# A change to a kernel

A Trainium2 kernel in raw Bass. Each change is traced through the code before it is run; then its result is given, and at the end why.

## The inputs

From the reference program:

~~~python
D_MODEL = 1024
BATCH = 1
SEQ = 1024
DEPTH = 1
N_MIXERS = 3
NORM_EPS = 1e-6
POOL_WINDOWS = (2, 4, 8, 16)
POOL_GROUPS = len(POOL_WINDOWS)
POOL_CH = D_MODEL // POOL_GROUPS
SCONV_WIDTH = 3
SSM_EXPAND = 2
SSM_D_INNER = SSM_EXPAND * D_MODEL
SSM_HEAD_DIM = 64
SSM_HEADS = SSM_D_INNER // SSM_HEAD_DIM
SSM_GROUPS = 4
SSM_STATE = 128
SSM_CONV_WIDTH = 4
SSM_CHUNK = 128
SSM_CONV_DIM = SSM_D_INNER + 2 * SSM_GROUPS * SSM_STATE
SSM_IN_DIM = SSM_D_INNER + SSM_CONV_DIM + SSM_HEADS
MOE_GROUPS = 4
MOE_EXPERTS_PER_GROUP = 8
MOE_EXPERTS = MOE_GROUPS * MOE_EXPERTS_PER_GROUP
MOE_TOP_K = 2
MOE_D_FF = 512
MOE_BLOCK = 128
N_POOL_LAYERS = len(range(0, DEPTH, N_MIXERS))
N_SCONV_LAYERS = len(range(1, DEPTH, N_MIXERS))
N_SSM_LAYERS = len(range(2, DEPTH, N_MIXERS))
kernel_name = "hybrid_pool_conv_ssd_hmoe"
_drawn_inputs = setup_inputs
def setup_inputs(seed: int = 0) -> dict:
    key = jax.random.key(seed)
    ks = jax.random.split(key, 24)
    f32 = jnp.float32
    d = D_MODEL
    def nrm(k, shape, fan_in):
        return jax.random.normal(k, shape, f32) * (fan_in ** -0.5)
    def gain(k, shape):
        return 1.0 + 0.05 * jax.random.normal(k, shape, f32)
    dt0 = jnp.exp(jax.random.uniform(ks[13], (N_SSM_LAYERS, SSM_HEADS), f32)
                  * (np.log(0.1) - np.log(0.001)) + np.log(0.001))
    dt_bias = dt0 + jnp.log(-jnp.expm1(-dt0))
    a_log = jnp.log(jax.random.uniform(ks[14], (N_SSM_LAYERS, SSM_HEADS), f32, 1.0, 16.0))
    return {
        "x": jax.random.normal(ks[0], (BATCH, SEQ, d), f32),
        "norm_mix": gain(ks[1], (DEPTH, d)),
        "norm_ffn": gain(ks[2], (DEPTH, d)),
        "norm_final": gain(ks[3], (d,)),
        "pool_w": nrm(ks[4], (N_POOL_LAYERS, POOL_GROUPS, POOL_CH, POOL_CH), POOL_CH),
        "pool_scale": gain(ks[5], (N_POOL_LAYERS, d)),
        "sconv_in_w": nrm(ks[6], (N_SCONV_LAYERS, d, 3 * d), d),
        "sconv_taps": nrm(ks[7], (N_SCONV_LAYERS, SCONV_WIDTH, d), SCONV_WIDTH),
        "sconv_out_w": nrm(ks[8], (N_SCONV_LAYERS, d, d), d),
        "ssm_in_w": nrm(ks[9], (N_SSM_LAYERS, d, SSM_IN_DIM), d),
        "ssm_conv_w": nrm(ks[10], (N_SSM_LAYERS, SSM_CONV_WIDTH, SSM_CONV_DIM), SSM_CONV_WIDTH),
        "ssm_conv_b": 0.01 * jax.random.normal(ks[11], (N_SSM_LAYERS, SSM_CONV_DIM), f32),
        "ssm_dt_bias": dt_bias,
        "ssm_a_log": a_log,
        "ssm_d": gain(ks[12], (N_SSM_LAYERS, SSM_HEADS)),
        "ssm_norm_w": gain(ks[15], (N_SSM_LAYERS, SSM_D_INNER)),
        "ssm_out_w": nrm(ks[16], (N_SSM_LAYERS, SSM_D_INNER, d), SSM_D_INNER),
        "router_group_w": nrm(ks[17], (DEPTH, d, MOE_GROUPS), d),
        "router_group_b": 0.01 * jax.random.normal(ks[18], (DEPTH, MOE_GROUPS), f32),
        "router_expert_w": nrm(ks[19], (DEPTH, d, MOE_EXPERTS), d),
        "router_expert_b": 0.01 * jax.random.normal(ks[20], (DEPTH, MOE_EXPERTS), f32),
        "expert_w_gu": nrm(ks[21], (DEPTH, MOE_EXPERTS, d, 2 * MOE_D_FF), d),
        "expert_w_down": nrm(ks[22], (DEPTH, MOE_EXPERTS, MOE_D_FF, d), MOE_D_FF),
    }
def setup_inputs(seed=0):
    import zlib
    import numpy as np
    out = dict(_drawn_inputs(seed))
    spreads = {}
    factors = {'router_group_b': 3.305, 'router_expert_b': 4.576}
    for name, (base, spread) in spreads.items():
        noise = np.random.default_rng([zlib.crc32(name.encode()), seed]).standard_normal(out[name].shape)
        drawn = base * np.exp(spread * noise) if base else spread * noise
        out[name] = __import__('jax').numpy.asarray(drawn.astype(out[name].dtype))
    for name, factor in factors.items():
        out[name] = (out[name] * factor).astype(out[name].dtype)
    return out
~~~

## The kernel

This version passes the check below. Parts that the changes do not touch are left out, as marked.

~~~python
from contextlib import ExitStack
import numpy as np
import concourse.bass as bass
from concourse import mybir
def hybrid_pool_moe(nc, x, norm_mix, norm_ffn, norm_final, pool_w, pool_scale,
                    w_rg, b_rg, w_re, b_re, w_gu, w_down, out):
    f32, f32r, bf16 = mybir.dt.float32, mybir.dt.float32r, mybir.dt.bfloat16
    i32, u32 = mybir.dt.int32, mybir.dt.uint32
    ALU, ACT, AX = mybir.AluOpType, mybir.ActivationFunctionType, mybir.AxisListType.X
    P = 128
    TOKENS, D = x.shape[1], x.shape[2]
    TILES = TOKENS // P
# ... lines 13 to 15 left out
    NG = w_rg.shape[2]
    E = w_re.shape[2]
    NJ = E // NG
    NL = NG + E
    K = 2
    F = w_down.shape[2]
    KD, KF = D // P, F // P
    N = 512
    OVERFLOW = K * TOKENS // P - 1
    BLOCKS = E + OVERFLOW + 1
    FAR = 100000.0
# ... lines 27 to 39 stand in the diff
            return ctx.enter_context(nc.semaphore(name))
        KB = 1024
        ARENA = 204 * KB
        base = (nc.sbuf_base + 31) // 32 * 32
        ctx.enter_context(nc.sbuf_tensor("arena", [P, ARENA // 4], f32))
        def at(name, shape, dt, offset):
            return nc.alloc_sbuf_tensor_at(name, shape, dt, offset=base + offset)
# ... lines 47 to 57 stand in the diff
        hid = at("hid", [P, KF, P], f32, WORK + 18 * KB)
        h_hi = at("h_hi", [P, KF, P], f32r, WORK + 20 * KB)
        h_lo = at("h_lo", [P, KF, P], f32r, WORK + 22 * KB)
        ysb = at("ysb", [P, D], f32, WORK + 24 * KB)
# ... lines 62 to 76 left out
        iota_p = at("iota_p", [P, P], bf16, WORK + 20 * KB)
        iota_b = at("iota_b", [P, BLOCKS], f32, WORK + 20 * KB + 256)
        tile_no = at("tile_no", [P, K * TILES], f32, WORK + 20 * KB + 448)
        part_no = at("part_no", [P, 1], f32, WORK + 20 * KB + 512)
# ... lines 81 to 87 stand in the diff
        band_w = at("band_w", [P, NG, P], f32, RW + 20 * KB)
        halo_w = at("halo_w", [P, NG, HALO], f32, RW + 22 * KB)
        tri_f = at("tri_f", [P, P], f32, RW + 22 * KB + 256)
        nm_rows = at("nm_rows", [KD, P], f32, RW + 22 * KB + 768)
# ... lines 92 to 94 left out
        def room(first, last):
            cursor[0], cursor[1] = first, last
        def tmp(name, shape, dt=f32):
            size = int(np.prod(shape)) * (2 if dt == bf16 else 4)
            here = cursor[0]
            cursor[0] += (size + 31) // 32 * 32
            assert cursor[0] <= cursor[1], name
            return at(name, [P] + list(shape), dt, here)
        KT = K * TILES
# ... lines 104 to 114 stand in the diff
        t64 = [tmp(f"t64_{n}", [TILES, NJ]) for n in range(5)]
        t8 = [tmp(f"t8_{n}", [TILES]) for n in range(8)]
        room(WORK + 20 * KB + 576, WORK + 22 * KB)
        chosen = tmp("chosen", [TILES + 1, E], bf16)
        PAD = E // 2
        run = [tmp(f"run{n}", [PAD + E]) for n in range(2)]
# ... lines 121 to 127 stand in the diff
        k16 = [small(f"k16_{n}", [P, KT], f32) for n in range(4)]
        k16i = [small(f"k16i_{n}", [P, KT], i32) for n in range(2)]
        row16 = small("row16", [P, KT], bf16)
        slot = [small(f"slot{n}", [P, BLOCKS], f32) for n in range(2)]
        ident = small("ident", [P, P], f32)
        logit = small("logit", [P, TILES, NL], f32)
        bias = small("bias", [P, NL], f32)
        ss = small("ss", [P, TILES], f32)
        rs = small("rs", [P, TILES], f32)
        ss2 = small("ss2", [P, TILES], f32)
        rs2 = small("rs2", [P, TILES], f32)
        count0 = small("count0", [P, NG], f32)
        ncount0 = small("ncount0", [P, NG], f32)
# ... lines 141 to 150 stand in the diff
        psum = ctx.enter_context(nc.psum_tensor("psum", [P, 8, N], f32))
        bank = lambda b, n=1: psum[:, b:b + n, :].rearrange("p b n -> p (b n)")
        PT, PY, NXT, LG, MISC, SLOTS = bank(0, 2), bank(2, 2), bank(4, 2), bank(6), bank(7), bank(6)
        GU, Y, XT, HT = bank(0, 2), bank(2, 2), bank(4, 2), bank(6)
# ... lines 155 to 167 left out
        squares = sem("squares")
# ... lines 169 to 175 left out
        res_made = sem("res_made")
        squares2 = sem("squares2")
        nx_made = sem("nx_made")
# ... lines 179 to 185 left out
        e_shift = sem("e_shift")
        e_exp = sem("e_exp")
# ... lines 188 to 204 stand in the diff
        x_split = sem("x_split")
        silu_done = sem("silu_done")
# ... lines 207 to 209 left out
        h_split = sem("h_split")
        y_copied = sem("y_copied")
# ... lines 212 to 221 stand in the diff
        MAIN = E * PER_STEP
        def pair(s, j):
            if isinstance(s, int) and s == 0:
                return j
            if isinstance(s, int) and s == E:
                return PER_STEP * E - (PER_STEP - GU_PAIRS) + (j - GU_PAIRS)
            return s * PER_STEP + (j - (PER_STEP - GU_PAIRS))
        def slot_of(s0, j, ring):
# ... lines 230 to 243 stand in the diff
                with eng.Fori(0, n) as v:
                    body(v)
            return n
        @block.sync
        def _(sp):
            def load_x(i):
                sp.dma_start(res[:, i, :], x_rows[i * P:(i + 1) * P, :]).then_inc(x_in[i], 16)
            load_x(0)
            sp.dma_start(nm_rows[:], norm_mix.rearrange("a (j p) -> (a j) p", p=P)).then_inc(nm_in, 16)
            load_x(1)
            sp.dma_start(pw_in[:], pool_w[0].rearrange("g (j p) d -> p (g j) d", p=P)).then_inc(mix_w_in, 16)
            sp.dma_start(sc_all[:], pool_scale.to_broadcast([P, D])).then_inc(mix_w_in, 16)
            load_x(2)
            sp.dma_start(nf_all[:], norm_ffn.to_broadcast([P, D])).then_inc(nf_in, 16)
            sp.dma_start(wr_g[:], w_rg[0].rearrange("(p k) e -> p (k e)", k=KD)).then_inc(router_w_in, 16)
# ... lines 259 to 264 stand in the diff
                q = slot_of(s0, j, RAW)
                src = gu_rows if j < GU_PAIRS else dn_rows
# ... lines 267 to 276 stand in the diff
            main_steps(sp, step)
            sp.wait_ge(over_made, 1)
            n = sp.value_load(n_over[0:1, 0:1], min_val=0, max_val=OVERFLOW)
            with sp.If(n):
                with sp.Fori(0, n) as v:
                    e = sp.value_load(over_e[0:1, bass.ds(v, 1)], min_val=0, max_val=E - 1)
                    for j in range(PER_STEP):
                        sp.wait_ge(lo_done, v * PER_STEP + (MAIN - PER_STEP + j + 1))
                        src = gu_rows if j < GU_PAIRS else dn_rows
# ... lines 286 to 300 stand in the diff
            chain = [0]
            def link(ins):
                chain[0] += 1
                ins.then_inc(consts, 1)
                pool.wait_ge(consts, chain[0])
# ... lines 306 to 312 left out
            nc.gpsimd.affine_select(out=ident[:], in_=ident[:], compare_op=ALU.not_equal, fill=1.0,
                                    base=0, pattern=[[-1, P]], channel_multiplier=1)
            link(nc.gpsimd.affine_select(out=band_w[:], in_=band_w[:], compare_op=ALU.is_ge, fill=0.0,
                                         base=0, pattern=[[0, NG], [1, P]], channel_multiplier=-1))
            for g, w in enumerate(WINDOWS):
                last = nc.gpsimd.affine_select(out=band_w[:, g, :], in_=band_w[:, g, :],
# ... lines 319 to 321 left out
            for g, w in enumerate(WINDOWS):
                nc.gpsimd.affine_select(out=halo_w[:, g, :], in_=halo_w[:, g, :], compare_op=ALU.is_ge,
                                        fill=0.0, base=w - 1 - P, pattern=[[-1, HALO]],
                                        channel_multiplier=1)
            nc.gpsimd.affine_select(out=tri_f[:], in_=tri_f[:], compare_op=ALU.is_gt, fill=0.0,
                                    base=0, pattern=[[1, P]], channel_multiplier=-1)
            nc.gpsimd.iota(iota_p[:], [[1, P]], base=0, channel_multiplier=0,
# ... lines 329 to 335 stand in the diff
            nc.gpsimd.iota(steps7[:], [[P, OVERFLOW // 2]], base=P, channel_multiplier=0,
                           allow_small_or_imprecise_dtypes=True)
# ... lines 338 to 341 left out
            def store(i):
                pool.wait_ge(nx_made, i + 1)
# ... lines 344 to 347 left out
            for par in range(2):
                pool.wait_ge(nx_stored[par], 16 * (TILES // 2))
# ... lines 350 to 420 stand in the diff
                    act.wait_ge(pooled, i - XS + 2)
                nc.scalar.activation(xs_hi[:, i % XS, :], res[:, i, :], ACT.Identity,
                                     scale=rs[:, i:i + 1]).then_inc(xs_hi_done, 1)
            def split_pooled(i):
                act.wait_ge(pooled, i + 1)
                if i >= 1:
                    act.wait_ge(mixed, i)
                nc.scalar.activation(pt_hi[:].rearrange("p k t -> p (k t)"), PT, ACT.Copy)\
# ... lines 429 to 435 stand in the diff
                    act.wait_ge(logits_done, i - 1)
                nc.scalar.activation(nxT[:, i % 2, :, :].rearrange("p k t -> p (k t)"), NXT, ACT.Copy)\
# ... lines 438 to 443 left out
            nc.scalar.activation(pw_hi[:], pw[:], ACT.Copy).then_inc(pw_hi_done, 1)
# ... lines 445 to 457 left out
            def router_exps():
# ... lines 459 to 461 left out
                nc.scalar.activation(t8[3][:], t8[2][:], ACT.Exp).then_inc(e_exp, 1)
            def split_pair(s, s0, j, use):
                q = slot_of(s0, j, RAW)
                act.wait_ge(raw_in[q], use)
                if not (isinstance(s, int) and pair(s, j) < SPLIT):
# ... lines 467 to 476 stand in the diff
                    .then_inc(x_hi_done, 1)
            def silu_block(s, gu_end):
                act.wait_ge(pair_used, gu_end)
                if not (isinstance(s, int) and s == 0):
                    act.wait_ge(hid_made, s)
                nc.scalar.activation(silu[:], GU[:, 0:F], ACT.Silu).then_inc(silu_done, 1)
            def split_h_block(s, dn_end):
# ... lines 484 to 486 left out
                nc.scalar.activation(h_hi[:].rearrange("p k t -> p (k t)"), HT, ACT.Copy)\
                    .then_inc(h_hi_done, 1)
            def copy_y(s, dn_end):
# ... lines 490 to 502 stand in the diff
                        if s0 < E:
                            split_x_block(s)
                    if s0 == 0 and j == SPLIT:
# ... lines 506 to 512 stand in the diff
            copy_y(E - 1, MAIN)
            act.wait_ge(over_made, 1)
            n = act.value_load(n_over[0:1, 0:1], min_val=0, max_val=OVERFLOW)
            with act.If(n):
# ... lines 517 to 523 stand in the diff
                    split_x_block(v + E)
                    for j in range(GU_PAIRS):
                        over_pair(j)
                    silu_block(v + E, first + GU_PAIRS)
                    split_h_block(v + E, first)
# ... lines 529 to 545 stand in the diff
            def link(ins):
                chain[0] += 1
                ins.then_inc(dve_step, 1)
                dve.wait_ge(dve_step, chain[0])
            V = nc.vector
            def scale_x(i):
                dve.wait_ge(squares, i + 1)
                V.reciprocal(rs[:, i:i + 1], rs[:, i:i + 1]).then_inc(scales, 1)
# ... lines 554 to 559 left out
            for g, w in enumerate(WINDOWS):
                last = V.tensor_scalar(count0[:, g:g + 1], count0[:, g:g + 1], float(w), None, ALU.min)
# ... lines 562 to 579 left out
            last.then_inc(pw_made, 1)
# ... lines 581 to 591 left out
            V.tensor_tensor(pw_lo[:], pw[:], pw_hi[:].bitcast(f32), ALU.subtract).then_inc(pw_split, 1)
# ... lines 593 to 598 left out
            def add_mixed(i):
# ... lines 600 to 607 left out
                last.then_inc(res_made, 1)
            def norm_2(m):
                dve.wait_ge(squares2, m + 1)
# ... lines 611 to 614 left out
                V.scalar_tensor_tensor(nx[:, m % 2, :, :].rearrange("t k p -> t p k"),
# ... lines 616 to 618 left out
                                       ALU.mult, ALU.mult).then_inc(nx_made, 1)
# ... lines 620 to 636 left out
            def low_first(j):
                dve.wait_ge(hi_done, j + 1)
                V.tensor_tensor(w_lo[:, j, :], raw[:, j, :], w_hi[:, j, :].bitcast(f32),
                                ALU.subtract).then_inc(lo_done, 1)
            def bc(ap, axis, shape):
                return ap.unsqueeze(axis).to_broadcast(shape)
# ... lines 643 to 690 left out
            ends = a[:, PAD:]
# ... lines 692 to 697 left out
            V.tensor_copy(k16[1][:], k16i[0][:])
            link(V.tensor_tensor(prod[:], pick[:], e32[1][:].unsqueeze(1).unsqueeze(1).to_broadcast(SK),
                                 ALU.mult))
            link(V.tensor_reduce(by_k(k16[2][:]), prod[:], AX, ALU.add))
# ... lines 702 to 735 stand in the diff
                q = slot_of(s0, j, SPLIT)
                V.tensor_tensor(w_lo[:, q, :], raw[:, slot_of(s0, j, RAW), :],
                                w_hi[:, q, :].bitcast(f32), ALU.subtract).then_inc(lo_done, 1)
# ... lines 739 to 751 left out
            def low_h(s):
                dve.wait_ge(h_hi_done, s + 1)
# ... lines 754 to 760 stand in the diff
                        hidden(s - 1)
                        if s0 < E:
# ... lines 763 to 768 stand in the diff
                        low_pair(s, s0, j)
            main_steps(dve, step)
            dve.wait_ge(over_made, 1)
            n = dve.value_load(n_over[0:1, 0:1], min_val=0, max_val=OVERFLOW)
            with dve.If(n):
                with dve.Fori(0, n) as v:
                    def over_pair(j):
                        dve.wait_ge(hi_done, v * PER_STEP + (MAIN + j + 1))
                        V.tensor_tensor(w_lo[:, j % SPLIT, :], raw[:, j, :],
                                        w_hi[:, j % SPLIT, :].bitcast(f32), ALU.subtract)\
                            .then_inc(lo_done, 1)
# ... lines 780 to 782 left out
                    hidden(v + E)
# ... lines 784 to 802 stand in the diff
            pe.wait_ge(consts, 2)
            pe.wait_ge(nm_in, 16)
            nc.tensor.transpose(MISC[:, 0:KD], nm_rows[:], ident[0:KD, 0:KD]).then_inc(nm_turned, 1)
            def pool_tile(i):
# ... lines 807 to 811 left out
                for c in range(KD):
# ... lines 813 to 816 left out
                    for n, (xs, par, mask, c0, width) in enumerate(terms):
                        last = mm(PT[:, c0:c0 + width], xs[:, par, cols], mask,
                                  start=(n == 0), stop=(n == len(terms) - 1))
                last.then_inc(pooled, 1)
            def mix_tile(i):
# ... lines 822 to 824 left out
                if i >= 1:
                    pe.wait_ge(res_made, i)
# ... lines 827 to 832 left out
                last.then_inc(mixed, 1)
            def turn_tile(i):
                pe.wait_ge(nx_made, i + 1)
# ... lines 836 to 839 left out
                last.then_inc(nx_turned, 1)
            def logits_tile(i):
# ... lines 842 to 847 left out
                last.then_inc(logits_done, 1)
# ... lines 849 to 862 left out
            for i in range(TILES):
                last = mm(MISC[:, (i + 1) * E:(TILES + 1) * E].rearrange("p (i e) -> p i e", e=E), ones[:],
                          chosen[:, i:i + 1, :].to_broadcast([P, TILES - i, E]),
# ... lines 866 to 871 stand in the diff
                              start=(n == 0 and hot is part_of), stop=(n == KT - 1 and hot is tile_of))
            last.then_inc(slotted, 1)
            def products(dst, hi, lo, j0, chunks, slot, cols=1024):
                for c in range(2):
                    ch = j0 + c
                    for a, b in ((hi, w_hi), (hi, w_lo), (lo, w_hi)):
                        for n in range(2):
                            last = mm(dst[:, n * N:(n + 1) * N], a[:, ch, :],
                                      b[:, slot, c * D + n * N:c * D + (n + 1) * N],
# ... lines 881 to 893 stand in the diff
                if not (isinstance(s, int) and s == 0):
                    pe.wait_ge(h_split, s)
                for c in range(KF):
                    last = nc.tensor.transpose(HT[:, c * P:(c + 1) * P], hid[:, c, :], ident[:])
                last.then_inc(hid_turned, 1)
            def gu_pair(s, j, q, slot):
# ... lines 900 to 903 left out
                pe.wait_ge(lo_done, q + 1)
                products(GU, x_hi, x_lo, 2 * j, KD, slot).then_inc(pair_used, 1)
            def dn_pair(s, j, q, slot):
                if j == 0:
                    pe.wait_ge(h_split, s + 1)
                    if not (isinstance(s, int) and s == 0):
                        pe.wait_ge(y_copied, s)
# ... lines 911 to 926 stand in the diff
                    turn_h(s)
            main_steps(pe, step)
            pe.wait_ge(over_made, 1)
# ... lines 930 to 936 stand in the diff
                    for j in range(GU_PAIRS, PER_STEP):
                        dn_pair(v + E, j - GU_PAIRS, v * PER_STEP + (MAIN + j), j % SPLIT)
_INS = ["x", "norm_mix", "norm_ffn", "norm_final", "pool_w", "pool_scale", "router_group_w",
# ... lines 940 to 953 left out
~~~

## The check

Each version is built for the chip and then run in the instruction-level simulator with its race detector on. The run must end, and the outputs must be finite and agree with the reference within bounds. A version can fail by a data race, a semaphore race, a deadlock, NaN or inf, wrong values, a read of memory that it has not written, or a refusal by the build. The simulator fills memory that was never written with NaN and refuses most reads of bytes that still belong to an earlier tile.

## Change 1, to the kernel above

~~~diff
--- before.py
+++ after.py
@@ -27,13 +27,14 @@
     PAIR = 2 * D
     PER_STEP = (KD + KF) // 2
     GU_PAIRS = KD // 2
-    RAW, SPLIT = 2 * PER_STEP, 3
+    RAW, SPLIT = 15, 3
+    UNROLL = 5
     gu_rows = w_gu[0].rearrange("e (p k) f -> e p (k f)", k=KD)
     dn_rows = w_down[0].rearrange("e (p k) d -> e p (k d)", k=KF)
     x_rows = x[0]
     out_rows = out[0]
     normed = nc.dram_tensor("normed", [TOKENS, D], f32).ap()
-    expert_out = nc.dram_tensor("expert_out", [K * TOKENS, D], f32).ap()
+    total = nc.dram_tensor("total", [TOKENS, D], f32).ap()
     ctx = ExitStack()
     with ctx:
         def sem(name):
@@ -47,11 +48,14 @@
         def small(name, shape, dt):
             return ctx.enter_context(nc.sbuf_tensor(name, shape, dt))
         raw = at("raw", [P, RAW, PAIR], f32, 0)
-        HI, LO, RES, WORK = 96 * KB, 120 * KB, 144 * KB, 176 * KB
+        EXTRA, HI, LO, WORK = 120 * KB, 128 * KB, 152 * KB, 176 * KB
+        RES_SLOT = RAW - 4
+        RES = RES_SLOT * 8 * KB
         w_hi = at("w_hi", [P, SPLIT, PAIR], f32r, HI)
         w_lo = at("w_lo", [P, SPLIT, PAIR], f32r, LO)
         res = at("res", [P, TILES, D], f32, RES)
-        xg = at("xg", [P, 2, D], f32, WORK)
+        nfin = at("nfin", [P, D], f32, EXTRA)
+        xg = at("xg", [P, D], f32, WORK)
         x_hi = at("x_hi", [P, KD, P], f32r, WORK + 8 * KB)
         x_lo = at("x_lo", [P, KD, P], f32r, WORK + 12 * KB)
         silu = at("silu", [P, F], f32, WORK + 16 * KB)
@@ -81,7 +85,7 @@
         steps7 = at("steps7", [P, OVERFLOW // 2], f32, WORK + 20 * KB + 544)
         junk = at("junk", [P, D], bf16, WORK + 22 * KB)
         nf_all = at("nf_all", [P, D], f32, WORK + 24 * KB)
-        RW = (RAW - 3) * 4 * PAIR
+        RW = RES - 3 * 4 * PAIR
         pw_in = at("pw_in", [P, KD, 2 * P], f32, RW)
         pw = at("pw", [P, KD, 2 * P], f32, RW + 8 * KB)
         sc_all = at("sc_all", [P, D], f32, RW + 16 * KB)
@@ -104,11 +108,13 @@
         room(WORK + 8 * KB, WORK + 16 * KB)
         pick = tmp("pick", [K, TILES, E])
         prod = tmp("prod", [K, TILES, E])
+        part_of = tmp("part_of", [KT, BLOCKS], bf16)
+        room(EXTRA + 4 * KB, EXTRA + 8 * KB)
         is_row = tmp("is_row", [KT, P], bf16)
         room(WORK + 24 * KB, WORK + 28 * KB)
         byg = tmp("byg", [TILES, NG, NJ])
         over = tmp("over", [E, OVERFLOW // 2])
-        part_of = tmp("part_of", [KT, BLOCKS], bf16)
+        is_blk = tmp("is_blk", [KT, BLOCKS], bf16)
         room(WORK + 22 * KB, WORK + 24 * KB)
         t32 = [tmp(f"t32_{n}", [TILES, NG]) for n in range(2)]
         first_g = tmp("first_g", [TILES, NG])
@@ -121,7 +127,8 @@
         e32 = [tmp(f"e32_{n}", [E]) for n in range(2)]
         room(WORK + 16 * KB, WORK + 18 * KB)
         tile_of = tmp("tile_of", [KT, BLOCKS], bf16)
-        room(WORK + 19 * KB + 768 + 256 - 0, WORK + 20 * KB)
+        gate_of = [at(f"gate_of{n}", [P, KT, BLOCKS], bf16, WORK + where)
+                   for n, where in enumerate((4 * KB, 4 * KB + 1536, 18 * KB))]
         late = at("late", [P, OVERFLOW + 1, E], f32, WORK + 16 * KB)
         late_n = at("late_n", [P, OVERFLOW + 1], f32, WORK + 24 * KB + 128)
         gexp = at("gexp", [P, TILES, NG], f32, WORK + 24 * KB)
@@ -141,10 +148,13 @@
         fix0 = small("fix0", [P, NG], f32)
         eps = small("eps", [P, 1], f32)
         nm = small("nm", [P, KD], f32)
-        gate = small("gate", [P, K, TILES], f32)
+        gate = small("gate", [P, KT], f32)
+        gate_rest = small("gate_rest", [P, 2, KT], f32)
+        gate_part = small("gate_part", [P, 3, KT], bf16)
+        gate_all = small("gate_all", [P, BLOCKS], f32)
+        gate_now = small("gate_now", [P, 1], f32)
         src_all = small("src_all", [P, BLOCKS], i32)
-        dst_all = small("dst_all", [P, BLOCKS], i32)
-        src_now = small("src_now", [P, 2], i32)
+        src_now = small("src_now", [P, 1], i32)
         dst_now = small("dst_now", [P, 1], i32)
         over_e = small("over_e", [P, OVERFLOW + 1], i32)
         n_over = small("n_over", [P, 1], i32)
@@ -188,17 +198,23 @@
         chosen_made = sem("chosen_made")
         ranked = sem("ranked")
         rows_made = sem("rows_made")
-        part_of_made = sem("part_of_made")
+        is_blk_made = sem("is_blk_made")
         tile_of_made = sem("tile_of_made")
         slotted = sem("slotted")
         tables_made = sem("tables_made")
+        gate_parts = sem("gate_parts")
+        gate_of_made = sem("gate_of_made")
+        gates_slotted = sem("gates_slotted")
+        gates_made = sem("gates_made")
+        res_stored = sem("res_stored")
         over_made = sem("over_made")
         raw_in = [sem(f"raw_in{i}") for i in range(RAW)]
         hi_done = sem("hi_done")
         lo_done = sem("lo_done")
         pair_used = sem("pair_used")
         idx_now = sem("idx_now")
-        gathered = [sem(f"gathered{i}") for i in range(2)]
+        gathered = sem("gathered")
+        gate_put = sem("gate_put")
         xg_clear = sem("xg_clear")
         x_turned = sem("x_turned")
         x_hi_done = sem("x_hi_done")
@@ -212,10 +228,7 @@
         y_stored = sem("y_stored")
         y_in = [sem(f"y_in{i}") for i in range(TILES)]
         nfin_in = sem("nfin_in")
-        total_made = sem("total_made")
         squares3 = sem("squares3")
-        scales3 = sem("scales3")
-        scaled3 = sem("scaled3")
         out_made = sem("out_made")
         out_stored = sem("out_stored")
         block = ctx.enter_context(nc.Block())
@@ -230,14 +243,15 @@
             return pair(s0, j) % ring
         def parts(s0):
             return [j for j in range(PER_STEP) if (j < GU_PAIRS or s0 > 0) and (j >= GU_PAIRS or s0 < E)]
-        def main_steps(eng, step, last=2):
+        def main_steps(eng, step):
+            turns = (E - 5) // UNROLL
             for s in range(3):
-                step(s, s)
-            with eng.Fori(0, (E - 2 - last) // 2) as i:
-                for u in (3, 4):
-                    step(i * 2 + u, u)
-            for s in range(E + 1 - last, E + 1):
-                step(s, s)
+                step(s, s, 0)
+            with eng.Fori(0, turns) as i:
+                for u in range(3, 3 + UNROLL):
+                    step(i * UNROLL + u, u, i)
+            for s in range(3 + turns * UNROLL, E + 1):
+                step(s, s, 0)
         def overflow_blocks(eng, body):
             n = eng.value_load(n_over[0:1, 0:1], min_val=0, max_val=OVERFLOW)
             with eng.If(n):
@@ -259,6 +273,8 @@
             sp.dma_start(wr_e[:], w_re[0].rearrange("(p k) e -> p (k e)", k=KD)).then_inc(router_w_in, 16)
             for i in range(3, TILES):
                 load_x(i)
+            sp.dma_start(nfin[:], norm_final.rearrange("(a d) -> a d", a=1).to_broadcast([P, D]))\
+                .then_inc(nfin_in, 16)
             sp.dma_start(bias[:, 0:NG], b_rg.to_broadcast([P, NG])).then_inc(bias_in, 16)
             sp.dma_start(bias[:, NG:NL], b_re.to_broadcast([P, E])).then_inc(bias_in, 16)
             def load(s, s0, j, e):
@@ -267,10 +283,17 @@
                 c = j if j < GU_PAIRS else j - GU_PAIRS
                 sp.dma_start(raw[:, q, :], src[bass.ds(e, 1), :, c * PAIR:(c + 1) * PAIR]
                              .rearrange("a p n -> (a p) n")).then_inc(raw_in[q], 16)
-            def step(s, s0):
+            def step(s, s0, turn):
                 for j in parts(s0):
-                    if isinstance(s, int) and pair(s, j) == RAW - 3:
+                    if isinstance(s, int) and pair(s, j) == RES_SLOT - 3:
                         sp.wait_ge(pw_split, 1)
+                    if isinstance(s, int) and RES_SLOT <= pair(s, j) < RAW:
+                        for i in (2 * (pair(s, j) - RES_SLOT), 2 * (pair(s, j) - RES_SLOT) + 1):
+                            sp.wait_ge(res_made, i + 1)
+                            sp.dma_start(total[i * P:(i + 1) * P, :], res[:, i, :])\
+                                .then_inc(res_stored, 16)
+                        sp.wait_ge(nx_made, i + 1)
+                        sp.wait_ge(res_stored, 16 * (i + 1))
                     if not (isinstance(s, int) and pair(s, j) < RAW):
                         sp.wait_ge(lo_done, pair(s, j) - RAW + 1)
                     load(s, s0, j, s if j < GU_PAIRS else s - 1)
@@ -286,15 +309,12 @@
                         c = j if j < GU_PAIRS else j - GU_PAIRS
                         sp.dma_start(raw[:, j, :], src[bass.ds(e, 1), :, c * PAIR:(c + 1) * PAIR]
                                      .rearrange("a p n -> (a p) n")).then_inc(raw_in[j], 16)
-            sp.wait_ge(lo_done, n * PER_STEP + MAIN)
             sp.wait_ge(y_stored, n * 16 + 16 * E)
-            by_choice = expert_out.rearrange("(k i p) d -> i p k d", k=K, p=P)
             for i in range(TILES):
-                sp.dma_start(raw[:, i, :].rearrange("p (k d) -> p k d", k=K), by_choice[i])\
-                    .then_inc(y_in[i], 16)
+                sp.dma_start(raw[:, i, 0:D], total[i * P:(i + 1) * P, :]).then_inc(y_in[i], 16)
             for i in range(TILES):
                 sp.wait_ge(out_made, i + 1)
-                sp.dma_start(out_rows[i * P:(i + 1) * P, :], raw[:, i, 0:D]).then_inc(out_stored, 16)
+                sp.dma_start(out_rows[i * P:(i + 1) * P, :], raw[:, i, D:2 * D]).then_inc(out_stored, 16)
             sp.wait_ge(out_stored, 16 * TILES)
         @block.gpsimd
         def _(pool):
@@ -329,7 +349,7 @@
                            allow_small_or_imprecise_dtypes=True)
             nc.gpsimd.iota(iota_b[:], [[1, BLOCKS]], base=0, channel_multiplier=0,
                            allow_small_or_imprecise_dtypes=True)
-            nc.gpsimd.iota(tile_no[:], [[P, KT]], base=0, channel_multiplier=0,
+            nc.gpsimd.iota(tile_no[:], [[0, K], [P, TILES]], base=0, channel_multiplier=0,
                            allow_small_or_imprecise_dtypes=True)
             nc.gpsimd.iota(part_no[:], [[0, 1]], base=1, channel_multiplier=1,
                            allow_small_or_imprecise_dtypes=True)
@@ -350,71 +370,71 @@
             pool.wait_ge(nx_turned, TILES)
             nc.gpsimd.memset(xg[:], 0.0).then_inc(xg_clear, 1)
             pool.wait_ge(xg_clear, 1)
-            pool.wait_ge(part_of_made, 1)
+            pool.wait_ge(is_blk_made, 1)
             hot = [P, KT, BLOCKS]
-            nc.gpsimd.tensor_tensor(tile_of[:], part_of[:], tile_no[:].unsqueeze(2).to_broadcast(hot),
+            nc.gpsimd.tensor_tensor(tile_of[:], is_blk[:], tile_no[:].unsqueeze(2).to_broadcast(hot),
                                     ALU.mult).then_inc(tile_of_made, 1)
             pool.wait_ge(tables_made, 1)
-            def last_row(s, rows):
-                return rows - 1 if isinstance(s, int) else pool.snap((s | (rows - 1)) & (rows - 1))
-            def gather(s, s0, copies):
-                par = s0 % 2
-                col = s if isinstance(s, int) else bass.ds(s, 1)
-                nc.gpsimd.tensor_copy(src_now[:, par:par + 1],
-                                      src_all[:, s:s + 1] if isinstance(s, int) else src_all[:, col])\
-                    .then_inc(idx_now, 1)
+            def last_row(s, more):
+                return TOKENS - 1 if isinstance(s, int) else pool.snap((s | (more * TOKENS - 1)) & (TOKENS - 1))
+            def column(s):
+                return slice(s, s + 1) if isinstance(s, int) else bass.ds(s, 1)
+            def gather(s, copies):
+                nc.gpsimd.tensor_copy(src_now[:], src_all[:, column(s)]).then_inc(idx_now, 1)
                 pool.wait_ge(idx_now, copies)
                 pool.indirect_dma_start(
-                    out=xg[:, par, :], out_offset=None, in_=normed[:, :],
-                    in_offset=bass.IndirectOffsetOnAxis(ap=src_now[:, par:par + 1].bitcast(u32), axis=0),
-                    bounds_check=last_row(s, TOKENS), oob_is_err=False).then_inc(gathered[par], 16)
+                    out=xg[:], out_offset=None, in_=normed[:, :],
+                    in_offset=bass.IndirectOffsetOnAxis(ap=src_now[:].bitcast(u32), axis=0),
+                    bounds_check=last_row(s, 1), oob_is_err=False).then_inc(gathered, 16)
             def scatter(s, copies):
-                if not (isinstance(s, int) and s == 0):
+                if isinstance(s, int) and s == 0:
+                    pool.wait_ge(res_stored, 16 * TILES)
+                    pool.wait_ge(gates_made, 1)
+                else:
                     pool.wait_ge(y_stored, s * 16)
-                nc.gpsimd.tensor_copy(dst_now[:],
-                                      dst_all[:, s:s + 1] if isinstance(s, int) else dst_all[:, bass.ds(s, 1)])\
-                    .then_inc(idx_now, 1)
+                nc.gpsimd.tensor_copy(gate_now[:], gate_all[:, column(s)]).then_inc(gate_put, 1)
+                nc.gpsimd.tensor_copy(dst_now[:], src_all[:, column(s)]).then_inc(idx_now, 1)
                 pool.wait_ge(idx_now, copies)
                 pool.wait_ge(y_copied, s + 1)
                 pool.indirect_dma_start(
-                    out=expert_out[:, :],
+                    out=total[:, :],
                     out_offset=bass.IndirectOffsetOnAxis(ap=dst_now[:].bitcast(u32), axis=0),
                     in_=ysb[:], in_offset=None,
-                    bounds_check=last_row(s, K * TOKENS), oob_is_err=False).then_inc(y_stored, 16)
-            gather(0, 0, 1)
-            gather(1, 1, 2)
-            def step(s, s0):
-                if s0 < E - 2:
+                    bounds_check=last_row(s, 2), oob_is_err=False,
+                    compute_op=ALU.add).then_inc(y_stored, 16)
+            gather(0, 1)
+            pool.wait_ge(gate_parts, 1)
+            for n in range(3):
+                last = nc.gpsimd.tensor_tensor(gate_of[n][:], is_blk[:],
+                                               gate_part[:, n, :].unsqueeze(2).to_broadcast(hot), ALU.mult)
+            last.then_inc(gate_of_made, 1)
+            def step(s, s0, turn):
+                if s0 < E - 1:
                     pool.wait_ge(x_turned, s + 1)
-                    gather(s + 2, s0 + 2, 2 * s + (2 if s0 else 3))
+                    gather(s + 1, s * 2 + (1 if s0 else 2))
                 if s0 > 0:
-                    scatter(s - 1, 2 * s + 3 if s0 < E - 2 else 2 * E - (E - s0))
-            main_steps(pool, step, 4)
+                    scatter(s - 1, s * 2 + 2 if s0 < E - 1 else E + s)
+            main_steps(pool, step)
             pool.wait_ge(over_made, 1)
             n = pool.value_load(n_over[0:1, 0:1], min_val=0, max_val=OVERFLOW)
             with pool.If(n):
                 with pool.Fori(0, n) as v:
                     pool.wait_ge(x_turned, v + E)
-                    gather(v + E, 0, v * 2 + (2 * E + 1))
+                    gather(v + E, v * 2 + (2 * E + 1))
                     scatter(v + E, v * 2 + (2 * E + 2))
-            pool.wait_ge(nfin_in, 16)
-            for m in range(TILES):
-                pool.wait_ge(scaled3, m + 1)
-                nc.gpsimd.tensor_tensor(raw[:, m, 0:D], raw[:, m, D:2 * D], nf_all[:], ALU.mult)\
-                    .then_inc(out_made, 1)
         @block.scalar
         def _(act):
             chain = [0]
-            def root_mean_square(where, i, sums, roots):
+            def root_mean_square(where, rows, i, sums, roots):
                 chain[0] += 1
-                nc.scalar.activation(where, res[:, i, :], ACT.Square, accum_out=sums[:, i:i + 1])\
+                nc.scalar.activation(where, rows, ACT.Square, accum_out=sums[:, i:i + 1])\
                     .then_inc(act_step, 1)
                 act.wait_ge(act_step, chain[0])
                 return nc.scalar.activation(roots[:, i:i + 1], sums[:, i:i + 1], ACT.Sqrt,
                                             scale=1.0 / D, bias=eps[:])
             def square(i):
                 act.wait_ge(x_in[i], 16)
-                root_mean_square(junk[:], i, ss, rs).then_inc(squares, 1)
+                root_mean_square(junk[:], res[:, i, :], i, ss, rs).then_inc(squares, 1)
             def split_x(i):
                 act.wait_ge(scales, i + 1)
                 if i >= XS:
@@ -429,7 +449,7 @@
                     .then_inc(pt_hi_done, 1)
             def square_2(i):
                 act.wait_ge(res_made, i + 1)
-                root_mean_square(junk[:], i, ss2, rs2).then_inc(squares2, 1)
+                root_mean_square(junk[:], res[:, i, :], i, ss2, rs2).then_inc(squares2, 1)
             def copy_turned(i):
                 act.wait_ge(nx_turned, i + 1)
                 if i >= 2:
@@ -467,10 +487,10 @@
                     act.wait_ge(pair_used, pair(s, j) - SPLIT + 1)
                 nc.scalar.activation(w_hi[:, slot_of(s0, j, SPLIT), :], raw[:, q, :], ACT.Copy)\
                     .then_inc(hi_done, 1)
-            def uses(s, s0, j):
+            def uses(s, s0, j, turn):
                 if isinstance(s, int):
                     return 16 * (pair(s, j) // RAW + 1)
-                return (s - s0) * 8 + 16 * (pair(s0, j) // RAW + 1)
+                return turn * (16 * UNROLL * PER_STEP // RAW) + 16 * (pair(s0, j) // RAW + 1)
             def split_x_block(s):
                 act.wait_ge(x_turned, s + 1)
                 nc.scalar.activation(x_hi[:].rearrange("p k t -> p (k t)"), XT, ACT.Copy)\
@@ -490,13 +510,14 @@
                 act.wait_ge(pair_used, dn_end)
                 if not (isinstance(s, int) and s == 0):
                     act.wait_ge(y_stored, s * 16)
-                nc.scalar.activation(ysb[:], Y, ACT.Copy).then_inc(y_copied, 1)
-            def step(s, s0):
+                act.wait_ge(gate_put, s + 1)
+                nc.scalar.activation(ysb[:], Y, ACT.Identity, scale=gate_now[:]).then_inc(y_copied, 1)
+            def step(s, s0, turn):
                 js = parts(s0)
                 for j in js:
                     if s0 == 0 and j == 0:
                         act.wait_ge(mixed, TILES)
-                    if s0 == 0 and j == SPLIT:
+                    if s0 == 0 and j == 1:
                         router_exps()
                     if s0 >= 1 and j == js[0]:
                         silu_block(s - 1, pair(s - 1, GU_PAIRS - 1) + 1 if s0 > 1 else GU_PAIRS)
@@ -506,7 +527,7 @@
                         split_x_block(s)
                     if s0 >= 1 and j == (2 if s0 < E else PER_STEP - 1):
                         split_h_block(s - 1, None if s0 == 1 else pair(s - 1, PER_STEP - 1) + 1)
-                    split_pair(s, s0, j, uses(s, s0, j))
+                    split_pair(s, s0, j, uses(s, s0, j, turn))
                     if s0 >= 2 and j == (2 if s0 < E else PER_STEP - 1):
                         copy_y(s - 2, pair(s - 1, PER_STEP - 1) + 1)
             main_steps(act, step)
@@ -517,7 +538,7 @@
                 with act.Fori(0, n) as v:
                     first = v * PER_STEP + MAIN
                     def over_pair(j):
-                        act.wait_ge(raw_in[j], v * 16 + 16 * (MAIN // RAW + 1))
+                        act.wait_ge(raw_in[j], v * 16 + 16 * ((MAIN - 1 - j) // RAW + 2))
                         act.wait_ge(pair_used, first + (j - SPLIT + 1))
                         nc.scalar.activation(w_hi[:, j % SPLIT, :], raw[:, j, :], ACT.Copy)\
                             .then_inc(hi_done, 1)
@@ -529,17 +550,9 @@
                     for j in range(GU_PAIRS, PER_STEP):
                         over_pair(j)
                     copy_y(v + E, first + PER_STEP)
-            act.wait_ge(y_stored, n * 16 + 16 * E)
-            act.dma_start(nf_all[:], norm_final.rearrange("(a d) -> a d", a=1).to_broadcast([P, D]))\
-                .then_inc(nfin_in, 16)
-            for i in range(TILES + 1):
-                if i < TILES:
-                    act.wait_ge(total_made, i + 1)
-                    root_mean_square(raw[:, i, 0:D], i, ss, rs).then_inc(squares3, 1)
-                if i >= 1:
-                    act.wait_ge(scales3, i)
-                    nc.scalar.activation(raw[:, i - 1, D:2 * D], res[:, i - 1, :], ACT.Identity,
-                                         scale=rs[:, i - 1:i]).then_inc(scaled3, 1)
+            for i in range(TILES):
+                act.wait_ge(y_in[i], 16)
+                root_mean_square(junk[:], raw[:, i, 0:D], i, ss, rs).then_inc(squares3, 1)
         @block.vector
         def _(dve):
             chain = [0]
@@ -702,34 +715,39 @@
             link(V.scalar_tensor_tensor(k16[3][:], k16[1][:], 0.0, k16[2][:], ALU.is_gt, ALU.mult))
             link(V.tensor_tensor(k16[3][:], k16[3][:], k16[1][:], ALU.add))
             link(V.tensor_tensor(k16[3][:], k16[3][:], k16[0][:], ALU.add))
-            V.tensor_tensor(part_of[:], bc(iota_b[:], 1, [P, KT, BLOCKS]), bc(k16[3][:], 2, [P, KT, BLOCKS]),
-                            ALU.is_equal).then_inc(part_of_made, 1)
+            V.tensor_tensor(is_blk[:], bc(iota_b[:], 1, [P, KT, BLOCKS]), bc(k16[3][:], 2, [P, KT, BLOCKS]),
+                            ALU.is_equal).then_inc(is_blk_made, 1)
             V.tensor_tensor(is_row[:], bc(iota_p[:], 1, [P, KT, P]), bc(row16[:], 2, [P, KT, P]),
                             ALU.is_equal)
-            dve.wait_ge(tile_of_made, 1)
-            V.tensor_scalar(part_of[:], part_of[:], part_no[:], None, ALU.mult).then_inc(rows_made, 1)
+            dve.wait_ge(is_blk_made, 1)
+            V.tensor_scalar(part_of[:], is_blk[:], part_no[:], None, ALU.mult).then_inc(rows_made, 1)
             V.tensor_copy(n_over[:], ends[:, E - 1:E])
             dve.wait_ge(slotted, 1)
             link(V.tensor_copy(slot[0][:], SLOTS[:, 0:BLOCKS]))
             link(V.tensor_scalar(slot[1][:], slot[0][:], 0.0, FAR, ALU.is_equal, ALU.mult))
-            link(V.tensor_tensor(slot[0][:], slot[1][:], slot[0][:], ALU.add))
-            V.tensor_scalar(dst_all[:], slot[0][:], -1.0, None, ALU.add)
-            link(V.tensor_scalar(slot[1][:], slot[0][:], float(TOKENS), -float(TOKENS), ALU.is_gt, ALU.mult))
             V.scalar_tensor_tensor(src_all[:], slot[1][:], -1.0, slot[0][:], ALU.add, ALU.add)\
                 .then_inc(tables_made, 1)
             V.tensor_tensor(t32[0][:], gl, bc(t8[0][:], 2, S4), ALU.subtract).then_inc(g_shift, 1)
             V.tensor_tensor(t8[2][:], t8[4][:], t8[1][:], ALU.subtract).then_inc(e_shift, 1)
-            low_first(1)
+            link(V.tensor_tensor(late[:], bc(ends, 1, [P, OVERFLOW + 1, E]),
+                                 bc(iota_b[:, 0:OVERFLOW + 1], 2, [P, OVERFLOW + 1, E]), ALU.is_le))
+            link(V.tensor_reduce(late_n[:], late[:], AX, ALU.add))
+            V.tensor_scalar(over_e[:], late_n[:], float(E - 1), None, ALU.min).then_inc(over_made, 1)
             dve.wait_ge(g_exp, 1)
             link(V.tensor_reduce(t8[5][:], gexp[:], AX, ALU.add))
             dve.wait_ge(e_exp, 1)
             link(V.scalar_tensor_tensor(t8[6][:], t8[3][:], 1.0, t8[5][:], ALU.add, ALU.mult))
-            link(V.reciprocal(gate[:, 0, :], t8[6][:]))
-            V.tensor_tensor(gate[:, 1, :], gate[:, 0, :], t8[3][:], ALU.mult)
-            link(V.tensor_tensor(late[:], bc(ends, 1, [P, OVERFLOW + 1, E]),
-                                 bc(iota_b[:, 0:OVERFLOW + 1], 2, [P, OVERFLOW + 1, E]), ALU.is_le))
-            link(V.tensor_reduce(late_n[:], late[:], AX, ALU.add))
-            V.tensor_scalar(over_e[:], late_n[:], float(E - 1), None, ALU.min).then_inc(over_made, 1)
+            link(V.reciprocal(gate[:, 0:TILES], t8[6][:]))
+            link(V.tensor_tensor(gate[:, TILES:KT], gate[:, 0:TILES], t8[3][:], ALU.mult))
+            left = gate[:]
+            for n in range(3):
+                last = V.tensor_copy(gate_part[:, n, :], left)
+                if n < 2:
+                    link(last)
+                    link(V.tensor_tensor(gate_rest[:, n, :], left, gate_part[:, n, :], ALU.subtract))
+                    left = gate_rest[:, n, :]
+            last.then_inc(gate_parts, 1)
+            low_first(1)
             low_first(2)
             def low_pair(s, s0, j):
                 dve.wait_ge(hi_done, pair(s, j) + 1)
@@ -754,7 +772,7 @@
                 V.tensor_tensor(h_lo[:].rearrange("p k t -> p (k t)"), HT,
                                 h_hi[:].rearrange("p k t -> p (k t)").bitcast(f32), ALU.subtract)\
                     .then_inc(h_split, 1)
-            def step(s, s0):
+            def step(s, s0, turn):
                 js = parts(s0)
                 for j in js:
                     if s0 >= 1 and j == js[0]:
@@ -763,6 +781,9 @@
                             low_x(s)
                     if s0 == 0 and j == SPLIT:
                         low_x(s)
+                    if s0 == 1 and j == 0:
+                        dve.wait_ge(gates_slotted, 1)
+                        V.tensor_copy(gate_all[:], MISC[:, 0:BLOCKS]).then_inc(gates_made, 1)
                     if s0 >= 1 and j == (2 if s0 < E else PER_STEP - 1):
                         low_h(s - 1)
                     if s0 > 0 or j >= SPLIT:
@@ -784,19 +805,12 @@
                     low_h(v + E)
                     for j in range(GU_PAIRS, PER_STEP):
                         over_pair(j)
-            for i in range(TILES + 1):
-                if i < TILES:
-                    dve.wait_ge(y_in[i], 16)
-                    for k in range(K):
-                        last = V.scalar_tensor_tensor(res[:, i, :], raw[:, i, k * D:(k + 1) * D],
-                                                      gate[:, k, i:i + 1], res[:, i, :],
-                                                      ALU.mult, ALU.add)
-                        if k < K - 1:
-                            link(last)
-                    last.then_inc(total_made, 1)
-                if i >= 1:
-                    dve.wait_ge(squares3, i)
-                    V.reciprocal(rs[:, i - 1:i], rs[:, i - 1:i]).then_inc(scales3, 1)
+            dve.wait_ge(nfin_in, 16)
+            for i in range(TILES):
+                dve.wait_ge(squares3, i + 1)
+                link(V.reciprocal(rs[:, i:i + 1], rs[:, i:i + 1]))
+                V.scalar_tensor_tensor(raw[:, i, D:2 * D], raw[:, i, 0:D], rs[:, i:i + 1], nfin[:],
+                                       ALU.mult, ALU.mult).then_inc(out_made, 1)
         @block.tensor
         def _(pe):
             mm = nc.tensor.matmul
@@ -866,6 +880,7 @@
                           start=False, stop=(i == TILES - 1))
             last.then_inc(ranked, 1)
             pe.wait_ge(rows_made, 1)
+            pe.wait_ge(tile_of_made, 1)
             for n in range(KT):
                 for hot in (part_of, tile_of):
                     last = mm(SLOTS[:, 0:BLOCKS], is_row[:, n, :], hot[:, n, :],
@@ -881,13 +896,20 @@
                                       start=(ch == 0 and a is hi and b is w_hi),
                                       stop=(ch == chunks - 1 and a is lo))
                 return last
-            def turn_x(s, s0, landed):
-                pe.wait_ge(gathered[s0 % 2], landed)
+            def slot_gates():
+                pe.wait_ge(gate_of_made, 1)
+                for n in range(KT):
+                    for m in range(3):
+                        last = mm(MISC[:, 0:BLOCKS], is_row[:, n, :], gate_of[m][:, n, :],
+                                  start=(n == 0 and m == 0), stop=(n == KT - 1 and m == 2))
+                last.then_inc(gates_slotted, 1)
+            def turn_x(s):
+                pe.wait_ge(gathered, s * 16 + 16)
                 if not (isinstance(s, int) and s == 0):
                     pe.wait_ge(x_split, s)
                 for c in range(KD):
                     last = nc.tensor.transpose(XT[:, c * P:(c + 1) * P],
-                                               xg[:, s0 % 2, c * P:(c + 1) * P], ident[:])
+                                               xg[:, c * P:(c + 1) * P], ident[:])
                 last.then_inc(x_turned, 1)
             def turn_h(s):
                 pe.wait_ge(hid_made, s + 1)
@@ -911,16 +933,16 @@
                 pe.wait_ge(lo_done, q + 1)
                 last = products(Y, h_hi, h_lo, 2 * j, KF, slot)
                 last.then_inc(pair_used, 1)
-            turn_x(0, 0, 16)
-            def step(s, s0):
+            turn_x(0)
+            def step(s, s0, turn):
                 for j in parts(s0):
                     q = slot_of(s0, j, SPLIT)
                     if j < GU_PAIRS:
                         gu_pair(s, j, pair(s, j), q)
+                    if s0 == 0 and j == 1:
+                        slot_gates()
                     if j == GU_PAIRS - 1 and s0 < E - 1:
-                        landed = 16 * ((s + 1) // 2 + 1) if isinstance(s, int) else \
-                            (s - s0) * 8 + 16 * ((s0 + 1) // 2 + 1)
-                        turn_x(s + 1, s0 + 1, landed)
+                        turn_x(s + 1)
                     if j >= GU_PAIRS:
                         dn_pair(s - 1, j - GU_PAIRS, pair(s, j), q)
                 if s0 < E:
@@ -930,7 +952,7 @@
             n = pe.value_load(n_over[0:1, 0:1], min_val=0, max_val=OVERFLOW)
             with pe.If(n):
                 with pe.Fori(0, n) as v:
-                    turn_x(v + E, 0, v * 16 + 16 * (E // 2 + 1))
+                    turn_x(v + E)
                     for j in range(GU_PAIRS):
                         gu_pair(v + E, j, v * PER_STEP + (MAIN + j), j % SPLIT)
                     turn_h(v + E)
~~~

### Trace

1. Hunks in order.
 - RAW 16→15 (PER_STEP = (8+4)/2 = 6), UNROLL 5; DRAM `expert_out`→`total`.
 - Arena: EXTRA 120K, HI 128K, LO 152K, RES = 11·8K = 88K, `nfin` at EXTRA, `xg` single.
 - RW = RES − 48K; `part_of`, `is_row`, `is_blk`, `gate_of` placed; gate tensors.
 - Semaphores: `gate_parts`, `gates_slotted`, `res_stored`, `gathered`, `gate_put` and others.
 - `main_steps` passes `turn`.
 - sp: `nfin` load, `res` stored to `total`, waits before slots 11..14, reload of `total`.
 - pool: `tile_no` pattern, gather and scatter with `compute_op=ALU.add`, `gate_of` products.
 - act: `uses`, `copy_y` scaled by gate, last square.
 - dve: tables, gate split, final scaling. pe: `slot_gates` in MISC, `turn_x`.

2. Arena map. `raw` is 15·8K = 0..120K. `nfin` is 120..124K, `is_row` 124..128K (16·128·2 = 4096 bytes, exact). HI 128..152K, LO 152..176K, WORK 176..204K. `res` is 88..120K, exactly slots 11..14. RW = 88−24 = 64K... computed: 3·4·PAIR = 12·2048 = 24576 bytes = 24K, so RW = 64K, slots 8..10, and RW+22K+768+512 stays below 88K. The sp wait on `pw_split` sits at pair 8 = RES_SLOT−3. This agrees.

3. WORK tables. BLOCKS = 32+15+1 = 48. [KT, BLOCKS] bf16 is 1536 bytes. `xg` is WORK..+4K. `gate_of` 0 and 1 are at 4K and 5.5K, ending at 7K; that area was `xg`'s second half. `gate_of` 2 is at 18K..19.5K, in `hid`. `part_of` follows `pick` and `prod` (2·8·32·4 = 2K each): 12K..13.5K, inside `x_lo`. `is_blk` follows `byg` (1K) and `over` (32·7·4 = 896): 24K+1920..+3456, within 28K, in `ysb`. `late` is 16·32·4 = 2K at 16K..18K, over `tile_of` and `silu`. `late_n` is at 24K+128 and `gexp` at 24K.

4. Does `late` overwrite `tile_of` early? It is written after `dve.wait_ge(slotted, 1)`, and the slot matmuls are its readers. Closed. Are `late_n` (24K+128..192) and `gexp` (24K, 8·4·4 = 128 bytes) clear of `is_blk`? They lie in `byg`, and `is_blk` begins at 24K+1920. Closed.

5. `gate_of` reads `is_blk` on pool; `ysb` overwrites it in the first `copy_y`, after `gate_put`, which follows `gates_made`, after `gate_of_made`. Closed. `silu` at 16K..18K overwrites `late` on act: `silu_block(0)` waits `pair_used` ≥ 4; pair 3 needs `lo_done` 4, later on dve than the reduce. Closed. `hid` overwrites `gate_of` 2: hidden(0) sits at s0 = 1, j = 0, before `gates_slotted` is awaited in the same iteration. Its prerequisite is `silu_done`, hence `pair_used` ≥ 4. In pe order `slot_gates` follows pair 1 and precedes pairs 2, 3; matmuls complete in program order per the Trainium skill, so `pair_used` 4 implies the gate matmuls are done. Closed.

6. x_lo over `part_of`: `low_x(0)` comes after `x_hi_done`, after `turn_x(0)`, after `slotted` on pe. x_hi at 8..12K covers `pick` and `prod`, dead by then on dve; act waits `x_turned`, which needs the gather, which needs `tables_made`. Closed. `xg` memset waits `nx_turned`; earlier tenants of WORK..4K existed before with the same memset of 8K. Now 4..8K is no longer cleared, and `gate_of` 0,1 write there: its prior tenants lie in unseen lines. Writes come after `gate_parts`, behind the whole routing and `nx_turned`, and pool's earlier memset, ordered by `nx_stored` and `nx_turned`, covered the same bytes. Closed.

7. Copies on `idx_now`: gather(0) =1. step 0: gather(1), copies 0+1? The expression is `s * 2 + (1 if s0 else 2)`: s=0 gives 2. step 1: gather(2) = 3, scatter(0) = 1·2+2 = 4. step 2: 5, 6. Step 30: gather(31) 61, scatter(29) 62. Step 31: E+s = 63; step 32: 64. Overflow v=0: 65, 66. Each matches.

8. Loop: turns = 27//5 = 5, u = 3..7, covering 3..27; the tail is 28..32. Slot consistency: 5·6 = 30 pairs, divisible by 15 and 3. `uses` adds turn·(16·30/15 = 32), correct. In a body with u up to 7, `s0 < E-1` is true. Symbolic `turn` multiplies as an expression. pair(s, 4) = 6s+2, pair(s,0) = 6s−2+0+... with j−(6−4)=j−2: s=1, j=0 gives 4. Good. Main end: s=32, j=4: 192−2 = 190. Good.

9. sp slots 11..14: pair 11 is at s=2, j=1, a Python step. `res_made` waits 1,2 etc., stores, then `nx_made` and `res_stored` 16·(i+1). `nx_made` ≥ i+1 means the second norm's dve read of `res` is done; act's `square_2` preceded it. Store semaphores in one count: waiting 16·(i+1) for all stores issued so far, so the total is the full count. Closed. Does loading pair 11 wait on anything circular? `res_made` is upstream. But pair 8 waits for `pw_split`; also fine.

10. Overflow slots use raw[:, j] with j 0..5 and act's count 16·((191−j)//15+2): j=0: 12+2 = 14 → pairs 0,15..180 are 13 uses, the 14th is overflow. j=5: 186//15 = 12, pairs 5..185 are 13. Agrees. sp's reload: lo_done v·6+186+j+1 frees the preceding block: for v=0 it waits for lo of pair 186+j, whereas slot j's last tenant is pair 180+j. Safe.

11. Removed: `sp.wait_ge(lo_done, n*PER_STEP + MAIN)`. The reload writes raw slots 0..7. It waits `y_stored` for all, which follows `y_copied` for all, after `pair_used` for all, hence after every lo and hi. Closed. Final output writes raw[:, i, D:2D] by dve, ordered likewise through `squares3`, `y_in`.

12. Final stage: act squares into `junk` (WORK+22K..24K), which is `h_lo`. Last readers of `h_lo` are down matmuls, ended before `y_stored`. `ss`, `rs` reused; dve reciprocal links before the scaling. Act Square writes ss and chain links. `nfin` awaited.

13. Scatter-add: consecutive scatters wait `y_stored` s·16; scatter 0 waits `res_stored` 128. Rows within a block are distinct tokens, since both choices of a token go to different experts. Padding: empty slots hold FAR−1, src beyond bounds, skipped. With `slot[0]`=0: slot[1]=FAR, src = FAR−1. Token id = tile·128 + part+1 − 1, k dropped by the `[0, K]` pattern. Right. `last_row` symbolic: (s | 2047) & 1023 = 1023; same for 1. Good.

14. Skipped gather rows keep older finite rows in `xg`; the memset seeds it. gate 0 for empty slots. Fine. WAR on `src_now`: the next gather copy follows `x_turned`, after the previous DMA. `dst_now`: `y_stored` awaited before. `gate_now`: same wait `y_stored` s·16, implying `copy_y` done; gate_now read by act after `gate_put` s+1. pool copies on gpsimd from SBUF, legal.

15. Deadlock question: scatter(0) waits `gates_made`, which dve makes at s0=1, j=0, after hidden(0) and low_x(1). low_x(1) needs x_turned 2, needing gather(1), issued by pool in step 0, before scatter(0). `slot_gates` needs `gate_of_made`, needing `gate_parts` from dve, before `low_first(1)`. dve's exps come from act: `router_exps` moved to j==1, before split_pair 1. act j=0 split was early via `low_first(0)`. pe pair 0 needs lo_done 1. If `low_first(1)` precedes pe pair 1, fine. `copy_y(0)` runs at act s=2, j=2, waiting `gate_put` 1: pool step 1 first gathers 2, needing `x_turned` 2. Fine. sp's waits at s=2 depend only on the mix. Closed.

16. MISC use: `ranked` results in bank 7 share with `slot_gates` `start=True`; `ranked` readers on dve precede `slotted`, hence `gate_parts`. The bank is read by dve only after `gates_slotted`. HT is bank(6), XT banks 4,5, so bank 7 is not reused later. LG and SLOTS share bank 6: `gl` is read after `slotted` at `g_shift`; `logit` in SBUF is the likely holder, unseen. `hid_turned` on HT comes after slot reads. Closed.

17. Cross-engine: dve `rows_made` no longer waits `tile_of_made`; pe now does. part_of is written by dve from `is_blk`, pool reads `is_blk`: both reads. `part_of` sits at 12K, not on a tensor under use by dve except after `prod`, ended. `is_row` at 124K is fresh. `is_blk` over `nf_all`: nf_all (WORK+24K) is read by norm_2, finished before. gate_parts split: n = 0,1,2 with links; bf16 parts sum to the fp32 gate. `gate_part` reads by pool waited.

18. Does any step fail? The riskiest new access is the sequence of accumulating scatters into `total`, closed by `pool.wait_ge(y_stored, s * 16)` and `res_stored`. No fault follows from the printed lines, so the forecast is that the check is met; the residual risk is the accumulating indirect DMA and hidden lines.

Verdict before the run: it passes the check (chance of passing: 77 in 100).

### Result

The version passed the check.

## Why change 1 passed

A near version failed with a data race:

~~~text
RaceCondition: Single-core race (core 0)
READ(tile_of_120) without proper synchronization with prior op WRITE(tile_of_120) which is Pool instruction #41, but this READ is only synchronized with Pool instructions through #31.
Prior Instruction I-682 :  PL TensorTensor wait:S[is_blk_made]>=1 out=[dt.bfloat16@tile_of_120_set:[[768, 128], [1, 768]]] in=[dt.bfloat16@is_blk_98_set:[[768, 128], [1, 768]], dt.float32@tile_no_78_set:[[16, 128], [1, 16], [0, 48]]] op=AluOpType.mult  update:S[tile_of_made]++1
[cut]
~~~

From that version to this one:

~~~diff
--- before.py
+++ after.py
@@ -881,4 +881,5 @@
             last.then_inc(ranked, 1)
             pe.wait_ge(rows_made, 1)
+            pe.wait_ge(tile_of_made, 1)
             for n in range(KT):
                 for hot in (part_of, tile_of):
~~~

One place that is easy to break is `tile_of`, which Pool now computes from `is_blk` while Vector separately writes `part_of`. In the kernel before the change, Vector ran `dve.wait_ge(tile_of_made, 1)` before scaling `part_of` in place. Its `rows_made` therefore also told TensorE that Pool had finished `tile_of`.

The change makes `part_of` its own buffer and Vector waits only on `is_blk_made`. `rows_made` no longer says anything about Pool's product. The slot matmuls read `tile_of[:, n, :]` through `hot in (part_of, tile_of)`, so TensorE needs that order from elsewhere, and in this version the wait stands on TensorE: `pe.wait_ge(tile_of_made, 1)`.

The near version lacks only that line. Its message names the write, the Pool TensorTensor that waits `is_blk_made` and raises `tile_of_made`, and says the read is synchronised with Pool only through #31, whereas the write is #41. The reader is not printed; it is likely the first slot matmul that takes `tile_of`.

The rule comes from the code and the message. The Trainium skill's architecture page agrees: engines run in parallel and synchronise only through semaphores. What a chip would do with the near version is not run.

The trace in hindsight. The forecast was right. Step 17 decided it: "rows_made no longer waits tile_of_made; pe now does". Step 18 ranked the accumulating scatters as the riskiest access, but the near version shows the `tile_of` read to be an access one line from failing.

Step 1 is false in two places. It says "RAW 16→15", but the old line is `RAW, SPLIT = 2 * PER_STEP, 3` with PER_STEP 6, so RAW went from 12 to 15. It also says "RW = RES − 48K"; 3·4·2048 bytes is 24K, as step 2 then computes. Step 15 is too narrow where it says that sp's waits at s=2 "depend only on the mix": pair 15, at j = 5, also waits `lo_done` ≥ 1, which comes from Vector's first split.

Step 6 rested on left-out lines for earlier tenants of the 4K to 8K area, step 15 on an unprinted `low_first(0)`, and step 16 on a guess about what `gl` reads. The pass settles these doubts, and those about the accumulating scatter, for the check only.

To carry over. When a change splits an in-place buffer in two and drops the producer's wait, list every engine that relied on that wait through a later semaphore, and check that each reader is still ordered after the other writer, for example by a wait on that writer itself, or on a semaphore that another engine raises after such a wait.
